# A change to a kernel

A Trainium2 kernel in Tile. Each change is traced through the code before it is run; then its result is given, and at the end why.

## The inputs

From the reference program:

~~~python
D_MODEL = 2048
BATCH = 1
SEQ = 256
DEPTH = 1
CTX_LEN = 256
GRID_W = 64
MIX_W = 2 * D_MODEL
SSD_W = MIX_W // 2
SSD_HEADS = 32
SSD_HEAD_DIM = SSD_W // SSD_HEADS
SSD_GROUPS = 8
SSD_STATE = 128
SSD_CHUNK = 128
CONV_W = 5
MLP_W = MIX_W - SSD_W
MLP_GROUPS = 16
MLP_GROUP_DIM = MLP_W // MLP_GROUPS
MLP_CHUNK = 128
GN = SSD_GROUPS * SSD_STATE
XBC_W = SSD_W + 2 * GN
DT_W = 2 * SSD_HEADS
IN_W = XBC_W + DT_W + SSD_W + 3 * MLP_W
EPS = 1e-6
kernel_name = "hybrid_ssd_chunkmlp_prefix_dit"
_drawn_inputs = setup_inputs
def setup_inputs(seed: int = 0) -> dict:
    key = jax.random.key(seed)
    ks = jax.random.split(key, 20)
    D = D_MODEL
    nrm = jax.random.normal
    x = nrm(ks[0], (BATCH, SEQ, D), jnp.float32)
    c = nrm(ks[1], (BATCH, D), jnp.float32)
    ctx = nrm(ks[2], (BATCH, CTX_LEN, D), jnp.float32)
    c_ctx = nrm(ks[3], (D,), jnp.float32)
    w_ada = nrm(ks[4], (DEPTH, D, 3 * D), jnp.float32) * (0.5 * D ** -0.5)
    b_ada = 0.01 * nrm(ks[5], (DEPTH, 3 * D), jnp.float32)
    g_pre = 1.0 + 0.05 * nrm(ks[6], (DEPTH, D), jnp.float32)
    g_post = 1.0 + 0.05 * nrm(ks[7], (DEPTH, D), jnp.float32)
    w_in = nrm(ks[8], (DEPTH, D, IN_W), jnp.float32) * D ** -0.5
    conv_w = nrm(ks[9], (DEPTH, CONV_W, XBC_W), jnp.float32) * CONV_W ** -0.5
    conv_b = 0.01 * nrm(ks[10], (DEPTH, XBC_W), jnp.float32)
    u_dt = jax.random.uniform(ks[11], (DEPTH, 2, SSD_HEADS), jnp.float32)
    dt0 = jnp.exp(u_dt * (np.log(0.1) - np.log(0.001)) + np.log(0.001))
    dt_bias = dt0 + jnp.log(-jnp.expm1(-dt0))
    a_log = jnp.log(jax.random.uniform(ks[12], (DEPTH, 2, SSD_HEADS), jnp.float32, 1.0, 16.0))
    d_skip = 1.0 + 0.1 * nrm(ks[13], (DEPTH, SSD_HEADS), jnp.float32)
    g_ssd = 1.0 + 0.05 * nrm(ks[14], (DEPTH, SSD_W), jnp.float32)
    g_v = 1.0 + 0.05 * nrm(ks[15], (DEPTH, MLP_W), jnp.float32)
    w_s = nrm(ks[16], (DEPTH, MLP_GROUPS, MLP_CHUNK, MLP_CHUNK), jnp.float32) * (0.5 * MLP_CHUNK ** -0.5)
    b_s = 1.0 + 0.05 * nrm(ks[17], (DEPTH, MLP_GROUPS, MLP_CHUNK), jnp.float32)
    g_mlp = 1.0 + 0.05 * nrm(ks[18], (DEPTH, MLP_W), jnp.float32)
    w_out = nrm(ks[19], (DEPTH, MIX_W, D), jnp.float32) * MIX_W ** -0.5
    return {"x": x, "c": c, "ctx": ctx, "c_ctx": c_ctx, "w_ada": w_ada, "b_ada": b_ada,
            "g_pre": g_pre, "g_post": g_post, "w_in": w_in, "conv_w": conv_w, "conv_b": conv_b,
            "dt_bias": dt_bias, "a_log": a_log, "d_skip": d_skip, "g_ssd": g_ssd, "g_v": g_v,
            "w_s": w_s, "b_s": b_s, "g_mlp": g_mlp, "w_out": w_out}
def setup_inputs(seed=0):
    import zlib
    import numpy as np
    out = dict(_drawn_inputs(seed))
    spreads = {}
    factors = {'ctx': 5.583,
     'c_ctx': 5.269,
     'b_ada': 4.933,
     'g_post': 3.74,
     'conv_b': 8.0,
     'd_skip': 5.914,
     'g_ssd': 5.385,
     'g_v': 8.0,
     'b_s': 6.198,
     'g_mlp': 5.461}
    for name, (base, spread) in spreads.items():
        noise = np.random.default_rng([zlib.crc32(name.encode()), seed]).standard_normal(out[name].shape)
        drawn = base * np.exp(spread * noise) if base else spread * noise
        out[name] = __import__('jax').numpy.asarray(drawn.astype(out[name].dtype))
    for name, factor in factors.items():
        out[name] = (out[name] * factor).astype(out[name].dtype)
    return out
~~~

## The kernel

This version passes the check below. Parts that the changes do not touch are left out, as marked.

~~~python
from contextlib import ExitStack
import concourse.bass as bass
import concourse.tile as tile
from concourse import mybir
from concourse.masks import make_identity
from concourse._compat import with_exitstack
F32 = mybir.dt.float32
F32R = mybir.dt.float32r
BF16 = mybir.dt.bfloat16
AF = mybir.ActivationFunctionType
ALU = mybir.AluOpType
PSUM = bass.MemoryType.PSUM
P = 128
D = 2048
KT = D // P
TOK = 512
EPS = 1e-6
NGRP = 8
# ... lines 19 to 21 left out
WST = 64 + NST * P
LAST = (-1, 4, 5, 0, 1, 2, 3, 6)
WSSD = (0, 1, 2, 3, 4, 12, 5, 6, 13, 7, 8, 14, 9, 10, 15, 11)
C_BADA, C_GPRE, C_GSSD, C_GMLP, C_BS, C_CW, C_CB, NPC = 0, 48, 64, 80, 96, 112, 272, 304
def _tile_order():
    order = []
    for g in range(NGRP):
# ... lines 29 to 50 left out
):
    nc = tc.nc
    ORDER = _tile_order()
    def mkpool(**kw):
        return tc.tile_pool(reuse_waits="tile", **kw)
    cpool = ctx.enter_context(mkpool(name="cpool", bufs=1))
    hpool = ctx.enter_context(mkpool(name="hpool", bufs=1))
    wp = {}
    def load_raw(src, name):
        raw = wp["raw"].tile([P, 2048], F32, tag="raw", name=name)
        nc.sync.dma_start(raw, src)
        return raw
    def split(raw, n, name):
        hi = wp["spl"].tile([P, n], F32R, tag="hi", name=f"hi_{name}")
        lo = wp["spl"].tile([P, n], F32R, tag="lo", name=f"lo_{name}")
        nc.scalar.copy(hi, raw)
        nc.vector.tensor_tensor(lo, raw, hi.bitcast(F32), op=ALU.subtract)
        return hi, lo
    ypad = ctx.enter_context(mkpool(name="ypad", bufs=1, side="right"))
    ypad.tile([P, 120], F32, name="ypad")
    ypool = ctx.enter_context(mkpool(name="ypool", bufs=1, side="right"))
    y = ypool.tile([P, 2, D], F32, tag="big16", name="y")
    st = ExitStack()
    stx = st.enter_context(mkpool(name="stx", bufs=1, side="right"))
    wp["spl"] = st.enter_context(mkpool(name="spl0", bufs=3, side="right"))
    st2 = st.enter_context(mkpool(name="st2", bufs=2, side="right"))
    st3 = st.enter_context(mkpool(name="st3", bufs=3, side="right"))
    stp = st.enter_context(mkpool(name="stp", bufs=1, side="right"))
    wp["raw"] = st.enter_context(mkpool(name="raw0", bufs=6, side="right"))
    pc = cpool.tile([P, NPC], F32, name="pc")
    nc.scalar.dma_start(pc, pcols)
    dtc = stp.tile([P, 64], F32, name="dtc")
    ident = cpool.tile([P, P], F32, name="ident")
    make_identity(nc, ident)
# ... lines 85 to 94 left out
    tri_le = tri(cpool, "tri_le", 1, False)
    tri_ge = tri(cpool, "tri_ge", -1, False)
    tri_lt = tri(cpool, "tri_lt", 1, True)
    tri_gt = tri(cpool, "tri_gt", -1, True)
    dsk = cpool.tile([P, 32], F32, name="dsk")
# ... lines 100 to 102 left out
    nc.vector.scalar_tensor_tensor(bsc1, pc[:, C_BADA + 16 : C_BADA + 32], 1.0, pc[:, C_GPRE : C_GPRE + 16],
                                   op0=ALU.add, op1=ALU.mult)
# ... lines 105 to 109 left out
    def mm3(ps, whi, wlo, k, start, stop, lat_only=False):
        s = slice(256, 512) if lat_only else slice(0, 512)
        nc.tensor.matmul(ps, lhsT=whi, rhs=hhi[k][:, s], start=start, stop=False)
        nc.tensor.matmul(ps, lhsT=whi, rhs=hlo[k][:, s], start=False, stop=False)
        nc.tensor.matmul(ps, lhsT=wlo, rhs=hhi[k][:, s], start=False, stop=stop)
    def bc(ap, axis, n):
        u = ap.unsqueeze(axis)
        shp = list(u.shape)
        shp[axis] = n
        return u.to_broadcast(shp)
    def yseg(j):
        return y[:, j // 4, (j % 4) * 512 : (j % 4 + 1) * 512]
    zq = (yseg(2), yseg(3), yseg(7)[:, 0:256])
    zdt = yseg(1)
    slot = (1, 2, 0, 3)
    zt, e = yseg(5)[:, 0:256], yseg(5)[:, 256:512]
    s1, pl = yseg(6)[:, 0:256], yseg(6)[:, 256:512]
    s2 = yseg(4)[:, 0:256]
    at = y[:, 0, 256:512].rearrange("p (t h) -> p t h", t=4)
    fold = yseg(7)[:, 256:320]
    A = yseg(7)[:, 320:384]
    nc.vector.tensor_reduce(fold, ident.rearrange("p (g m) -> p m g", g=2), axis=mybir.AxisListType.X, op=ALU.add)
    acp = ctx.enter_context(mkpool(name="acp", bufs=2, space=PSUM))
    sps = ctx.enter_context(mkpool(name="sps", bufs=6, space=PSUM))
    def spt(shape, name):
        return sps.tile(shape, F32, tag="s", name=name)
# ... lines 136 to 143 left out
    nc.vector.tensor_reduce(sel[:, 0], ident.rearrange("p (g m) -> p m g", g=4), axis=mybir.AxisListType.X, op=ALU.add)
    nc.vector.tensor_copy(sel[:, 1:4], bc(sel[:, 0], 1, 3))
# ... lines 146 to 151 left out
    def ada_load(*cs):
        for ci in cs:
            ada_raw[ci] = load_raw(wada[ci], f"ada_{ci}")
    ada_ps = {}
    def ada_mm(ci):
        u, n, k0, nk = ada_place(ci)
        if k0 == 0:
            ada_ps[u] = spt([P, 512], f"psada{u}")
        ps = ada_ps[u]
        raw = ada_raw.pop(ci)
        for kk in range(nk):
            k = k0 + kk
            for g in range(4):
                o = (kk * 4 + g) * n
                nc.tensor.matmul(ps[32 * g : 32 * g + 32, 0:n], lhsT=sc[:, k, :], rhs=raw[:, o : o + n],
                                 start=k == 0, stop=k == KT - 1)
    def ada_fin(u):
        ps = ada_ps.pop(u)
        n = 64 * len(UNITS[u])
        tr = st2.tile([P, 128], F32, tag="row", name=f"adat{u}")
        nc.vector.transpose(tr[:, 0:n], ps[:, 0:n])
        for q, kt in enumerate(UNITS[u]):
            nc.scalar.activation(ha[:, kt, :], tr[:, 64 * q : 64 * q + 2], AF.Identity, bias=bsc1[:, kt : kt + 1],
                                 scale=pc[:, C_GPRE + kt : C_GPRE + kt + 1])
            nc.scalar.activation(hb[:, kt, :], tr[:, 64 * q + 32 : 64 * q + 34], AF.Identity,
# ... lines 177 to 183 stand in the diff
        nc.sync.dma_start(w, wst[kt])
        wraw[kt] = w
    for t in range(4):
        nc.sync.dma_start(xT[:, 4 * t : 4 * t + 4, :].rearrange("p k t -> p (k t)"), xch[t])
    ada_load(0)
    wst_load(0)
    ada_load(1, 2, 3)
    wst_load(1)
    ada_load(4, 5)
    nc.scalar.activation(sc[:, :, 0:2], sc2, AF.Silu)
    nc.scalar.activation(sc2[:, 0, 0:1], epsc, AF.Sqrt)
    psw = spt([P, 512], "psw")
# ... lines 196 to 199 left out
    pss = spt([P, TOK], "pss")
    for k in range(KT):
        sq = yseg((1, 2, 3, 6, 0)[k % 5])
        if k % 2:
            nc.vector.tensor_tensor(sq, xT[:, k, :], xT[:, k, :], op=ALU.mult)
# ... lines 205 to 212 left out
    psb = spt([P, KT], "psb")
# ... lines 214 to 216 left out
    nc.scalar.activation(rc, psb, AF.Sqrt, bias=epsc, scale=1.0 / D)
    nc.vector.reciprocal(rc, rc)
    nc.vector.tensor_copy(ss4.rearrange("p (b i) -> p b i", i=32), bc(rc, 2, 32))
# ... lines 220 to 223 left out
    psdt = spt([P, TOK], "psdt")
    psx = []
    for i in range(6):
        psx.append(spt([P, 512], f"psx{i}") if i < 4 else acp.tile([P, 512], F32, tag="acc", name=f"psx{i}"))
    psx.append(psx[3][:, 256:512])
    psx[3] = psx[3][:, 0:256]
    def split_st(kt):
        raw = wraw[kt]
        hi = wp["spl"].tile([P, WST + 64], F32R, tag="hi", name=f"hi_st{kt}")
        lo = wp["spl"].tile([P, WST - 64], F32R, tag="lo", name=f"lo_st{kt}")
        nc.scalar.copy(hi[:, 64:], raw)
        nc.vector.tensor_tensor(hi[:, 0:64], raw[:, 0:64], hi[:, 64:P].bitcast(F32), op=ALU.subtract)
        nc.vector.tensor_tensor(lo, raw[:, 64:], hi[:, P:].bitcast(F32), op=ALU.subtract)
        return hi, lo
    def make_h(kt):
        sl = (slice(256, 512), slice(0, 256))
        for v, s in enumerate(sl):
            nc.vector.scalar_tensor_tensor(xT[:, kt, s], xT[:, kt, s], ha[:, kt, v : v + 1], rb[:, s],
                                           op0=ALU.mult, op1=ALU.mult)
        for v, s in enumerate(sl):
            nc.scalar.activation(hhi[kt][:, s], xT[:, kt, s], AF.Identity, bias=hb[:, kt, v : v + 1])
        for v, s in enumerate(sl):
            nc.vector.scalar_tensor_tensor(hlo[kt][:, s], xT[:, kt, s], hb[:, kt, v : v + 1],
                                           hhi[kt][:, s].bitcast(F32), op0=ALU.add, op1=ALU.subtract)
    def dt_tok():
        nc.scalar.copy(zdt, psdt)
        ps = spt([P, 4, 64], "pstok")
# ... lines 251 to 268 stand in the diff
        nxt = [("h", kt + 1), ("s", kt + 1)]
        if kt == 0:
            return m[:1] + [("a", 2)] + m[1:2] + [("a", 3)] + m[2:3] + [("f", 1)] + nxt + m[3:] + [("a", 4), ("a", 5)]
        if kt < 3:
            f = [("f", 2)] if kt == 1 else []
            return m[:3] + [("a", 2 * kt + 4)] + m[3:5] + [("a", 2 * kt + 5)] + f + nxt + m[5:]
        if kt == KT - 1:
            out_ = [("m", i) for i in LAST]
            out_.insert(3, ("t", 0))
            for i in range(2):
                out_.insert(out_.index(("m", 4 + i)) + 1, ("z", i))
# ... lines 280 to 284 left out
        return nxt[1:] + a + f + nxt[:1] + m
    def step(kt, what, i):
        if what == "a":
            ada_mm(i)
        elif what == "f":
            ada_fin(i)
        elif what == "h":
            make_h(i)
        elif what == "s":
            sp0[i] = split_st(i)
        elif what == "z":
# ... lines 296 to 302 stand in the diff
            nc.tensor.matmul(psdt, lhsT=whi[:, 0:P], rhs=hlo[kt], start=False, stop=kt == KT - 1)
        else:
            whi, wlo = sp0[kt]
            mm3(psx[i], whi[:, (i + 1) * P : (i + 2) * P], wlo[:, i * P : (i + 1) * P], kt,
                kt == 0 and i < 6, kt == KT - 1 and i != 3, ORDER[FIRST[i]] >= 24)
    sp0[0] = split_st(0)
    ada_fin(0)
    make_h(0)
    for kt in range(KT):
        if kt + 3 < KT:
            ada_load(2 * kt + 6, 2 * kt + 7)
        if kt + 2 < KT:
            wst_load(kt + 2)
        if kt == 5:
            nc.sync.dma_start(dtc, dtp[0:1].partition_broadcast(P))
            nc.sync.dma_start(A, dtp[1:2].partition_broadcast(P))
# ... lines 319 to 325 stand in the diff
    cvs = ExitStack()
# ... lines 327 to 332 stand in the diff
            for n, j in enumerate(WSSD) if j >= 12 for hf in range(2)}
    raws, halves = {}, {}
    pos = [0, 0]
    def load_to(n):
# ... lines 337 to 347 stand in the diff
                    nc.scalar.copy(hhi[t], rq)
                    nc.vector.tensor_tensor(hlo[t], rq, hhi[t].bitcast(F32), op=ALU.subtract)
            else:
# ... lines 351 to 357 stand in the diff
    seq = [0]
    def later(dt, fn):
        queue.append((now[0] + dt, seq[0], fn))
        seq[0] += 1
    def pump(dt=0.0, flush=False):
        now[0] += dt
        while True:
            due = [q for q in queue if flush or q[0] <= now[0]]
            if not due:
                return
            q = min(due)
# ... lines 369 to 399 stand in the diff
    arow = yseg(6)[0:32].rearrange("p (a q) -> p a q", a=4)
    acs = drp.tile([32, 4 * P], F32, name="acs")
    eu = ed.rearrange("p (u h) -> p u h", h=32)
    def wctx(t, d):
        return eu[:, 4 + t if d == 0 else t]
    def wlt(d):
# ... lines 406 to 414 stand in the diff
        a8 = at.rearrange("p t (d h) -> p (t d) h", d=2)
        terms = [
            (tri_lt, slice(0, 3), slice(3, 8, 2)),
            (tri_gt, slice(3, 6), slice(0, 5, 2)),
            (ones, slice(1, 5, 3), slice(3, 5)),
            (tri_le, slice(6, 9, 2), slice(0, 7, 6)),
            (tri_ge, slice(7, 10, 2), slice(1, 8, 6)),
            (ones, slice(10, 12), slice(0, 8, 7)),
        ]
# ... lines 424 to 429 stand in the diff
    def dt_rows():
        psa = spt([32, 4, P], "psa")
        for d in range(2):
            for c in range(2):
# ... lines 434 to 439 stand in the diff
        pst = spt([P, 4, 32], "pst")
        for a in range(4):
            nc.tensor.transpose(pst[:, a, :], arow[:, a, :], ident[0:32, 0:32])
        nc.scalar.mul(acol, pst, -1.0)
    rows_ = {}
    def row_load(g):
        if g >= NGRP:
            return
        R = cv1.tile([P, 4, 2, 2, P], F32, tag="R", name=f"R{g}")
        nc.gpsimd.dma_start(R.rearrange("p h d c q -> p (h d c q)"),
                            acs[4 * g : 4 * g + 4, :].rearrange("h x -> (h x)").unsqueeze(0).partition_broadcast(P))
        rows_[g] = R
    gs_ = {}
    def hp(ap):
        return ap.rearrange("p (h q) -> p h q", h=4)
    def ssd_x(g, xi):
        S = gs_.setdefault(g, {})
        if xi == 0:
            S["xk"] = cv2.tile([P, 4, 256], F32, tag="xk", name=f"xk{g}")
        xk = S["xk"]
        xt = done.pop(4 * g + xi)
# ... lines 461 to 467 stand in the diff
        xw = cv1.tile([P, 2, 2, 256], F32, tag="xw", name=f"xw{g}")
        for t in range(2):
            for d in range(2):
                nc.gpsimd.tensor_tensor(hp(xw[:, t, d, :]), hp(xk[:, t, :]), bc(wctx(t, d)[:, h4], 2, 64), op=ALU.mult)
        xl = cv1.tile([P, 2, 256], F32, tag="xl", name=f"xl{g}")
        for d in range(2):
            nc.gpsimd.tensor_tensor(hp(xl[:, d, :]), hp(xk[:, 2 + d, :]), bc(wlt(d)[:, h4], 2, 64), op=ALU.mult)
        S["xw"], S["xl"] = xw, xl
    def ssd_b(g):
        bt = done[4 * g + 2]
        bk = cv1.tile([P, 4, P], F32, tag="bk", name=f"bk{g}")
# ... lines 479 to 564 stand in the diff
        ps = spt([P, 2, 2, P], f"psy{g}")
        for c in range(2):
            for q in range(2):
                for hh in range(2):
# ... lines 569 to 616 stand in the diff
        for hf in range(2):
            whi, wlo = half(2 * n + hf)
            for kk in range(8):
                k = 8 * hf + kk
                w = slice(kk * P, (kk + 1) * P)
# ... lines 622 to 630 stand in the diff
        nc.vector.tensor_reduce(rr[:, i, :], ssq[:, i], axis=mybir.AxisListType.X, op=ALU.add)
        nc.vector.tensor_scalar(rr[:, i, :], rr[:, i, :], 1.0 / D, EPS, op0=ALU.mult, op1=ALU.add)
        nc.scalar.activation(rr[:, i, :], rr[:, i, :], AF.Sqrt)
        nc.vector.reciprocal(rr[:, i, :], rr[:, i, :])
    lt = ExitStack()
    gs = ExitStack()
    L_ = {}
    def open_lat():
        cvs.close()
        L_["big"] = ctx.enter_context(mkpool(name="big", bufs=2, side="right"))
        L_["lt2"] = lt.enter_context(mkpool(name="lt2", bufs=2))
        gsp = gs.enter_context(mkpool(name="gsp", bufs=1))
# ... lines 643 to 646 left out
        nc.scalar.activation(L_["cb2"], L_["cb2"], AF.Silu)
    def gate_tile(j):
        raw = load_raw(wada[2 * KT + j], f"gate{j}")
        nc.vector.scalar_tensor_tensor(L_["junk2"], raw, 1.0, L_["cb2"], op0=ALU.mult, op1=ALU.mult,
                                       accum_out=gate[:, j : j + 1])
    def gate_bcast():
        gs.close()
        gp = ctx.enter_context(mkpool(name="gp", bufs=1, side="right"))
# ... lines 655 to 657 left out
        nc.vector.tensor_tensor(gate[:, 0:16], gate[:, 0:16], pc[:, C_BADA + 32 : C_BADA + 48], op=ALU.add)
# ... lines 659 to 664 left out
        nc.scalar.copy(g1, ones[0:48])
        nc.vector.tensor_tensor(gk, ident[0:48, 0:16], ident[0:48, 32:48], op=ALU.add)
        def rows():
            ps = spt([48, P], "psgt")
            nc.tensor.matmul(ps, lhsT=gate, rhs=ident, start=True, stop=True)
            nc.scalar.copy(gh, ps)
            nc.vector.tensor_tensor(gl, ps, gh.bitcast(F32), op=ALU.subtract)
            nc.vector.tensor_copy(gh[32:48], gl[32:48].bitcast(F32))
        def expand(j):
            nc.vector.tensor_tensor(gd, bc(gh.bitcast(F32), 1, 4), bc(gk[:, 4 * j : 4 * j + 4], 2, P), op=ALU.mult)
        def spread(j):
            p = spt([P, 512], f"pg{j}")
            nc.tensor.matmul(p, lhsT=g1, rhs=gd, start=True, stop=True)
            gb = G[:, j * 512 : (j + 1) * 512]
            nc.vector.tensor_tensor(gb, p, gb, op=ALU.mult)
            if j < 3:
                expand(j + 1)
        later(2, rows)
        later(4, lambda: expand(0))
        for j in range(4):
            later(7 + 3 * j, lambda j=j: spread(j))
    def trans_split(src, j4, pair, gcol, dst_hi, dst_lo, nm):
        p = spt([P, 2, 256], f"pt{nm}{j4}{pair}")
        for jj in range(2):
            j = j4 * 4 + pair * 2 + jj
            for tk in range(2):
                nc.tensor.transpose(p[:, jj, tk * P : (tk + 1) * P], src[:, tk, j * P : (j + 1) * P], ident)
        for jj in range(2):
            j = j4 * 4 + pair * 2 + jj
            gc = pc[:, gcol + j : gcol + j + 1]
            nc.scalar.mul(dst_hi(j), p[:, jj, :], gc)
            nc.vector.scalar_tensor_tensor(dst_lo(j), p[:, jj, :], gc, dst_hi(j).bitcast(F32),
                                           op0=ALU.mult, op1=ALU.subtract)
    def lat_v(j4, pa):
        cols = slice(j4 * 512, (j4 + 1) * 512)
        for tk in range(2):
            nc.scalar.copy(L_["vt"][:, tk, cols], pa[tk])
# ... lines 702 to 705 left out
    def lat_vn(j4):
        cols = slice(j4 * 512, (j4 + 1) * 512)
# ... lines 708 to 711 left out
        for tk in range(2):
            vb = L_["vt"][:, tk, cols]
            nc.vector.scalar_tensor_tensor(vb, vb, rr[:, 0, tk : tk + 1], gvb, op0=ALU.mult, op1=ALU.mult)
        L_["ws"] = ws
    def lat_sg(j4):
        ws = L_["ws"]
        L_["sg"] = []
        for tk in range(2):
            p = spt([P, 512], f"psg{j4}{tk}")
# ... lines 721 to 724 left out
            L_["sg"].append(p)
    def lat_u(j4, pa):
        for tk in range(2):
            ub = L_["lt2"].tile([P, 512], F32, tag="uz", name=f"ub{j4}{tk}")
            nc.scalar.copy(ub, pa[tk])
            p = L_["sg"][tk]
            for gi in range(4):
                g = 4 * j4 + gi
                s = slice(gi * P, (gi + 1) * P)
                nc.vector.scalar_tensor_tensor(L_["vt"][:, tk, g * P : (g + 1) * P], p[:, s],
                                               pc[:, C_BS + g : C_BS + g + 1], ub[:, s], op0=ALU.add, op1=ALU.mult)
    def lat_z(kind, j4, pa):
        src = L_["vt"] if kind == 2 else y
        cols = slice(j4 * 512, (j4 + 1) * 512)
# ... lines 739 to 741 left out
        for tk in range(2):
            sz = L_["lt2"].tile([P, 512], F32, tag="uz", name=f"sz{kind}{j4}{tk}")
            nc.scalar.activation(sz, pa[tk], AF.Silu)
            tb = src[:, tk, cols]
            nc.vector.tensor_tensor(tb, tb, sz, op=ALU.mult)
# ... lines 747 to 757 left out
    for blk in range(16):
        kind, j4 = divmod(blk, 4)
        if blk % 2 == 0:
            pa = [acp.tile([P, 512], F32, tag="acc", name=f"pa{blk}{tk}") for tk in range(2)]
        else:
            pa = [spt([P, 512], f"pa{blk}{tk}") for tk in range(2)]
        if kind == 1:
            later(3 if j4 == 0 else 0, lambda j4=j4: lat_vn(j4))
            later(10, lambda j4=j4: lat_sg(j4))
        for u in range(8):
            whi, wlo = half(base + blk * 8 + u)
            for kk in range(2):
                k = 2 * u + kk
                w = slice(kk * 512, (kk + 1) * 512)
                for tk in range(2):
                    t = slice(256 + tk * P, 256 + (tk + 1) * P)
                    nc.tensor.matmul(pa[tk], lhsT=hhi[k][:, t], rhs=whi[:, w], start=k == 0, stop=False)
                    nc.tensor.matmul(pa[tk], lhsT=hhi[k][:, t], rhs=wlo[:, w], start=False, stop=False)
                    nc.tensor.matmul(pa[tk], lhsT=hlo[k][:, t], rhs=whi[:, w], start=False, stop=k == KT - 1)
# ... lines 777 to 782 stand in the diff
        if kind == 0:
            later(0, lambda j4=j4, pa=pa: lat_v(j4, pa))
        elif kind == 1:
            later(0, lambda j4=j4, pa=pa: lat_u(j4, pa))
        else:
            later(0, lambda kind=kind, j4=j4, pa=pa: lat_z(kind, j4, pa))
            for pair in range(2):
                later(5 + 2 * pair, lambda kind=kind, j4=j4, pair=pair: lat_t(kind, j4, pair))
        if blk == 9:
            later(3, gate_bcast)
    base += 128
    pump(flush=True)
    lt.close()
    op1 = ctx.enter_context(mkpool(name="op1", bufs=1))
    op2 = ctx.enter_context(mkpool(name="op2", bufs=2))
# ... lines 798 to 801 left out
    def oproj(hf, banks, order):
        live = {}
        for (j, tk, b) in order:
# ... lines 805 to 810 left out
            t = slice(tk * P, (tk + 1) * P)
            w = slice((b % 2) * 512, (b % 2 + 1) * 512)
# ... lines 813 to 816 left out
    def ofinish(tk, b, c0, n):
        t = slice(tk * P, (tk + 1) * P)
# ... lines 819 to 825 left out
    bk0 = [acp.tile([P, 512], F32, tag="acc", name=f"pm{i}") if i < 2 else spt([P, 512], f"pm{i}") for i in range(8)]
# ... lines 827 to 830 left out
    bk1 = [acp.tile([P, 512], F32, tag="acc", name=f"pq{i}") if i < 2 else spt([P, 512], f"pq{i}") for i in range(8)]
    oproj(1, bk1, [o for o in plain if o[0] < 12])
    parts = [(tk, b, 0, 512) for tk in range(2) for b in range(4)][:-1] + [(1, 3, 0, 256), (1, 3, 256, 256)]
    for part in parts:
# ... lines 835 to 840 left out
    def o_sum(tk, b, c0=0, n=512):
        cs = slice(b * 512 + c0, b * 512 + c0 + n)
        o = ob[:, tk, cs]
        nc.vector.scalar_tensor_tensor(o, bk1[tk * 4 + b][:, c0 : c0 + n], rr[:, 2, tk : tk + 1], o, op0=ALU.mult, op1=ALU.add)
# ... lines 845 to 847 left out
        if c0 == 0:
            ogs[tk, b] = op2.tile([P, 512], F32, tag="og", bufs=5, name=f"og{tk}{b}")
        nc.vector.tensor_tensor(ogs[tk, b][:, c0 : c0 + n], o, G[:, cs], op=ALU.mult)
    def o_rms(tk):
        r = ro[:, tk : tk + 1]
        nc.vector.tensor_reduce(r, oss[:, tk, :], axis=mybir.AxisListType.X, op=ALU.add)
        nc.scalar.activation(r, r, AF.Sqrt, bias=epso, scale=1.0 / D)
    def o_rec(tk):
        nc.vector.reciprocal(ro[:, tk : tk + 1], ro[:, tk : tk + 1])
    def o_out(tk, b):
        cs = slice(b * 512, (b + 1) * 512)
        xb = xf[tk][:, cs]
        nc.vector.scalar_tensor_tensor(xb, ogs[tk, b], ro[:, tk : tk + 1], xb, op0=ALU.mult, op1=ALU.add)
        (nc.scalar if b % 2 else nc.sync).dma_start(out[tk * P : (tk + 1) * P, cs], xb)
    man = ExitStack()
    man.enter_context(tc.manual_schedule(engines={ET.DVE}))
# ... lines 864 to 880 left out
    man.close()
_INS = ["xch", "xtok", "ccols", "crow", "wada", "pcols", "dtp", "dskip", "gpost", "gv", "wst", "wxbc", "wlat", "wsp", "wout"]
_OUTS = [((256, 2048), "float32")]
def _layout(i):
# ... lines 885 to 891 left out
    a["xch"] = xc.T.reshape(4, 4, P, TOK).transpose(0, 2, 1, 3).reshape(4, P, D)
    a["xtok"] = x.reshape(2, P, D)
    a["ccols"] = np.stack([c.reshape(KT, P).T, i["c_ctx"].reshape(KT, P).T], axis=2)
# ... lines 895 to 902 left out
    cw = i["conv_w"][0].reshape(5, 32, P)[:, order].transpose(2, 1, 0).reshape(P, 160)
    cb = i["conv_b"][0].reshape(32, P)[order].T
    a["pcols"] = np.concatenate(
        [i["b_ada"][0].reshape(48, P).T, i["g_pre"][0].reshape(KT, P).T, i["g_ssd"][0].reshape(KT, P).T,
         i["g_mlp"][0].reshape(KT, P).T, i["b_s"][0].T, cw, cb], axis=1)
# ... lines 908 to 913 left out
    xbc = wk[:, :, :4096].reshape(KT, P, 32, P)[:, :, order]
    a["wst"] = np.concatenate([wk[:, :, 4096:4160], xbc[:, :, list(FIRST)].reshape(KT, P, NST * P)], axis=2)
    a["wxbc"] = xbc[:, :, list(REST)].transpose(2, 1, 0, 3).reshape(len(REST), P, D)
    cols = {"z": 4160, "u": 6208, "v": 8256, "m": 10304}
    blocks = []
    for n in "vumz":
        w = wk[:, :, cols[n] : cols[n] + 2048].reshape(4, 4, P, 4, 512)
        blocks.append(w.transpose(3, 0, 2, 1, 4).reshape(16, P, 2048))
# ... lines 922 to 925 left out
def kernel(**inputs):
# ... lines 927 to 934 left out
    for name in _INS:
        a = _np.ascontiguousarray(laid[name])
        arrays[f"in_{name}_dram"] = a
        args.append(nc.dram_tensor(f"in_{name}_dram", a.shape, _mybir.dt.from_np(a.dtype), kind="ExternalInput").ap())
    for n, (shape, dtype) in enumerate(_OUTS):
        dt = _mybir.dt.from_np(_np.dtype(dtype))
        args.append(nc.dram_tensor(f"out_{n}_dram", shape, dt, kind="ExternalOutput").ap())
# ... lines 942 to 945 left out
~~~

## The check

Each version is built for the chip and then run in the instruction-level simulator with its race detector on. The run must end, and the outputs must be finite and agree with the reference within bounds. A version can fail by a data race, a semaphore race, a deadlock, NaN or inf, wrong values, a read of memory that it has not written, or a refusal by the build. The simulator fills memory that was never written with NaN and refuses most reads of bytes that still belong to an earlier tile. Tile gives a tile its slot at its first write; tiles of one tag take their slots in the order in which the code first writes them, while other ready work may be reordered; a deadlock over slots is found when the kernel is built.

## Change 1, to the kernel above

~~~diff
--- before.py
+++ after.py
@@ -177,7 +177,7 @@
                                  bias=pc[:, C_BADA + kt : C_BADA + kt + 1])
     ET = mybir.EngineType
     man = ExitStack()
-    man.enter_context(tc.manual_schedule(engines={ET.PE, ET.DVE, ET.Activation}))
+    man.enter_context(tc.manual_schedule(engines={ET.PE, ET.DVE, ET.Activation, ET.Pool}))
     wraw = {}
     def wst_load(kt):
         w = st3.tile([P, WST], F32, tag="wst", name=f"wst{kt}")
@@ -251,18 +251,6 @@
         for t in range(4):
             nc.tensor.matmul(ps[:, slot[t], :], lhsT=zdt[:, t * P : (t + 1) * P], rhs=fold, start=True, stop=True)
         nc.vector.tensor_tensor(zt.rearrange("p (t h) -> p t h", t=4), ps, bc(dtc, 1, 4), op=ALU.add)
-    def dt_softplus():
-        tc.keep_in_program_order(nc.scalar.activation(A, A, AF.Exp))
-        nc.vector.scalar_tensor_tensor(e, zt, -1.0, zt, op0=ALU.mult, op1=ALU.min)
-        nc.scalar.activation(e, e, AF.Exp)
-        nc.vector.tensor_scalar(s1, e, 2.0, None, op0=ALU.add)
-        nc.vector.reciprocal(s1, s1)
-        nc.vector.tensor_tensor(s1, s1, e, op=ALU.mult)
-        nc.vector.tensor_tensor(s2, s1, s1, op=ALU.mult)
-        nc.vector.tensor_scalar(pl, s2, 2.0 / 15.0, None, op0=ALU.mult)
-        for m in (13, 11, 9, 7, 5, 3):
-            nc.vector.scalar_tensor_tensor(pl, pl, 2.0 / m, s2, op0=ALU.add, op1=ALU.mult)
-        nc.vector.scalar_tensor_tensor(pl, pl, 2.0, s1, op0=ALU.add, op1=ALU.mult)
     sp0 = {}
     def row_steps(kt):
         m = [("m", i) for i in range(-1, NST)]
@@ -296,7 +284,6 @@
             nc.vector.tensor_copy(zq[i], psx[4 + i])
         elif what == "t":
             dt_tok()
-            dt_softplus()
         elif i < 0:
             whi, _ = sp0[kt]
             nc.tensor.matmul(psdt, lhsT=whi[:, 0:P], rhs=hhi[kt], start=kt == 0, stop=False)
@@ -319,7 +306,6 @@
             nc.sync.dma_start(dsk, dskip.partition_broadcast(P))
         for what, i in row_steps(kt):
             step(kt, what, i)
-    man.close()
     st.close()
     wp["raw"] = ctx.enter_context(mkpool(name="rawp", bufs=4))
     wp["spl"] = ctx.enter_context(mkpool(name="splp", bufs=4))
@@ -327,6 +313,7 @@
     drp = ctx.enter_context(mkpool(name="drp", bufs=1, space=bass.MemoryType.DRAM))
     cv1 = cvs.enter_context(mkpool(name="cv1", bufs=1))
     cv2 = cvs.enter_context(mkpool(name="cv2", bufs=2))
+    cv3 = cvs.enter_context(mkpool(name="cv3", bufs=3))
     stream = [wxbc[i] for i in range(len(REST))] + [wlat[i] for i in range(64)]
     stream += [wout[16 + j] for j in range(16)] + [wout[j] for j in WSSD]
     hold = {2 * (len(stream) - 16 + n) + hf: 4 * (j - 12) + 2 * hf
@@ -337,11 +324,23 @@
         while pos[0] < min(n, len(stream)):
             raws[pos[0]] = load_raw(stream[pos[0]], f"w{pos[0]}")
             pos[0] += 1
+    def raw_half(u):
+        load_to(u // 2 + 3)
+        return raws[u // 2][:, (u % 2) * 1024 : (u % 2 + 1) * 1024]
+    def split_hi(u):
+        raw = raw_half(u)
+        hi = wp["spl"].tile([P, 1024], F32R, tag="hi", name=f"hi_w{u}")
+        nc.scalar.copy(hi, raw)
+        halves[u] = (hi, None)
+    def split_lo(u):
+        hi = halves[u][0]
+        lo = wp["spl"].tile([P, 1024], F32R, tag="lo", name=f"lo_w{u}")
+        nc.vector.tensor_tensor(lo, raw_half(u), hi.bitcast(F32), op=ALU.subtract)
+        halves[u] = (hi, lo)
     def split_to(n):
         while pos[1] < min(n, 2 * len(stream)):
             u = pos[1]
-            load_to(u // 2 + 3)
-            raw = raws[u // 2][:, (u % 2) * 1024 : (u % 2 + 1) * 1024]
+            raw = raw_half(u)
             if u in hold:
                 for q in range(2):
                     rq, t = raw[:, q * 512 : (q + 1) * 512], hold[u] + q
@@ -351,7 +350,11 @@
                 halves[u] = split(raw, 1024, f"w{u}")
             pos[1] += 1
     def half(u):
-        split_to(u + 4)
+        if pos[1]:
+            split_to(u + 4)
+        else:
+            later(0.1, lambda: split_hi(u + 3))
+            later(1.4, lambda: split_lo(u + 3))
         return halves.pop(u)
     queue = []
     now = [0.0]
@@ -369,31 +372,40 @@
             queue.remove(q)
             q[2]()
     done = {}
-    def conv_silu(i, src):
+    def conv_tile(i, src, d0, ds):
         ch = ORDER[i]
         lat = ch >= 24
         n = 256 if lat else 512
-        acc = cv2.tile([P, n], F32, tag="acc", name=f"acc{i}")
         cw = pc[:, C_CW + 5 * i : C_CW + 5 * i + 5]
-        nc.scalar.activation(acc, src, AF.Identity, bias=pc[:, C_CB + i : C_CB + i + 1], scale=cw[:, 2:3])
         l0 = 0 if lat else 256
-        acc4 = acc[:, l0 : l0 + 256].rearrange("p (r t) -> p r t", r=4)
-        src4 = src[:, l0 : l0 + 256].rearrange("p (r t) -> p r t", r=4)
-        for k in (0, 1, 3, 4):
-            s = k - 2
-            parts = [(acc4, src4, 64)]
-            if not lat:
-                parts.append((acc[:, 0:256], src[:, 0:256], 256))
-            for (a, z, w) in parts:
-                o0, o1 = max(0, -s), w - max(0, s)
-                ao = a[..., o0:o1]
-                zi = z[..., o0 + s : o1 + s]
-                nc.vector.scalar_tensor_tensor(ao, zi, cw[:, k : k + 1], ao, op0=ALU.mult, op1=ALU.add)
-        tag = "xs" if ch < 16 else ("bs" if ch < 24 else "cs")
-        o = cv2.tile([P, n], F32, tag=tag, name=f"xbc{i}")
-        nc.scalar.activation(o, acc, AF.Silu)
-        done[i] = o
-    split_to(3)
+        T = {}
+        def tap0():
+            if ch < 16:
+                o = cv3.tile([P, n], F32, tag="xs", name=f"xbc{i}")
+            else:
+                o = cv2.tile([P, n], F32, tag="cs" if lat else "bs", name=f"xbc{i}")
+            nc.scalar.activation(o, src, AF.Identity, bias=pc[:, C_CB + i : C_CB + i + 1], scale=cw[:, 2:3])
+            T["o"] = o
+        def taps():
+            o = T["o"]
+            o4 = o[:, l0 : l0 + 256].rearrange("p (r t) -> p r t", r=4)
+            src4 = src[:, l0 : l0 + 256].rearrange("p (r t) -> p r t", r=4)
+            for k in (0, 1, 3, 4):
+                s = k - 2
+                parts = [(o4, src4, 64)]
+                if not lat:
+                    parts.append((o[:, 0:256], src[:, 0:256], 256))
+                for (a, z, w) in parts:
+                    o0, o1 = max(0, -s), w - max(0, s)
+                    ao = a[..., o0:o1]
+                    zi = z[..., o0 + s : o1 + s]
+                    nc.vector.scalar_tensor_tensor(ao, zi, cw[:, k : k + 1], ao, op0=ALU.mult, op1=ALU.add)
+        def silu():
+            nc.scalar.activation(T["o"], T["o"], AF.Silu)
+            done[i] = T["o"]
+        later(d0, tap0)
+        later(d0 + 0.9, taps)
+        later(d0 + ds, silu)
     dtt = cv1.tile([P, 4, 64], F32, name="dtt")
     ed = cv1.tile([P, 384], F32, name="ed")
     acol = yseg(7)[:, 384:512].rearrange("p (a h) -> p a h", a=4)
@@ -406,9 +418,26 @@
         return eu[:, 3 - d]
     eac = ed[:, 192:320].rearrange("p (c d h) -> p c d h", c=2, d=2)
     eat = ed[:, 320:384].rearrange("p (d h) -> p d h", d=2)
-    def dt_final():
+    def dt_all():
+        nc.scalar.activation(A, A, AF.Exp)
+        nc.vector.scalar_tensor_tensor(e, zt, -1.0, zt, op0=ALU.mult, op1=ALU.min)
+        split_hi(0)
+        nc.scalar.activation(e, e, AF.Exp)
+        split_lo(0)
+        split_hi(1)
+        nc.vector.tensor_scalar(s1, e, 2.0, None, op0=ALU.add)
+        nc.vector.reciprocal(s1, s1)
+        split_hi(2)
+        nc.vector.tensor_tensor(s1, s1, e, op=ALU.mult)
+        nc.vector.tensor_tensor(s2, s1, s1, op=ALU.mult)
+        nc.vector.tensor_scalar(pl, s2, 2.0 / 15.0, None, op0=ALU.mult)
+        split_lo(1)
+        for m in (13, 11, 9, 7, 5, 3):
+            nc.vector.scalar_tensor_tensor(pl, pl, 2.0 / m, s2, op0=ALU.add, op1=ALU.mult)
+        nc.vector.scalar_tensor_tensor(pl, pl, 2.0, s1, op0=ALU.add, op1=ALU.mult)
         nc.vector.scalar_tensor_tensor(dtt.rearrange("p t h -> p (t h)"), zt, 0.0, pl, op0=ALU.max, op1=ALU.add)
         nc.vector.scalar_tensor_tensor(at, dtt, -1.0, bc(A, 1, 4), op0=ALU.mult, op1=ALU.mult)
+        split_lo(2)
     def dt_decay():
         psd = spt([P, 384], "psd")
         pu = psd.rearrange("p (u h) -> p u h", h=32)
@@ -424,6 +453,7 @@
         for n, (m, dst, src) in enumerate(terms):
             nc.tensor.matmul(pu[:, dst, :], lhsT=m, rhs=a8[:, src, :], start=n == 0, stop=n == len(terms) - 1)
         nc.scalar.activation(ed, psd, AF.Exp)
+    def dt_weights():
         d8 = dtt.rearrange("p t (d h) -> p (t d) h", d=2)
         nc.vector.tensor_tensor(eu[:, 0:3], eu[:, 0:3], d8[:, 3:8:2], op=ALU.mult)
         nc.vector.tensor_tensor(eu[:, 3:6], eu[:, 3:6], d8[:, 0:5:2], op=ALU.mult)
@@ -434,6 +464,7 @@
                 nc.tensor.matmul(psa[:, d * 2 + c, :], lhsT=at[:, 3 * c, d * 32 : (d + 1) * 32],
                                  rhs=tri_le if d == 0 else tri_ge, start=True, stop=True)
         nc.scalar.copy(arow, psa)
+    def dt_out():
         nc.gpsimd.dma_start(acs, arow.rearrange("h a q -> h (a q)"))
         row_load(0)
     def dt_cols():
@@ -461,7 +492,7 @@
         p = spt([P, 4, P], f"ptx{g}{xi}")
         for t in range(4):
             nc.tensor.transpose(p[:, t, :], xt[:, t * P : (t + 1) * P], ident)
-        nc.scalar.copy(xk[:, :, xi * P : (xi + 1) * P], p)
+        later(0.7, lambda: nc.scalar.copy(xk[:, :, xi * P : (xi + 1) * P], p))
     def ssd_w(g):
         S = gs_[g]
         xk, h4 = S["xk"], slice(4 * g, 4 * g + 4)
@@ -479,86 +510,109 @@
         p = spt([P, 4, P], f"ptb{g}")
         for t in range(4):
             nc.tensor.transpose(p[:, t, :], bt[:, t * P : (t + 1) * P], ident)
-        nc.scalar.copy(bk, p)
+        later(0.7, lambda: nc.scalar.copy(bk, p))
         gs_.setdefault(g, {})["bk"] = bk
-    def ssd_d(g, c):
-        if g >= NGRP:
-            return
+    def ssd_d(g, c, h2):
+        R = rows_[g]
+        for h in (h2, h2 + 1):
+            for d in range(2):
+                nc.scalar.activation(R[:, h, d, c, :], R[:, h, d, c, :], AF.Identity,
+                                     bias=acol[:, 2 * d + c, 4 * g + h : 4 * g + h + 1])
+    def ssd_min(g, c):
         R = rows_[g]
         if c == 0:
             gs_.setdefault(g, {})["E"] = cv1.tile([P, 2, 4, P], F32, tag="E", name=f"E{g}")
-        E = gs_[g]["E"]
-        for h in range(4):
-            for d in range(2):
-                nc.scalar.activation(R[:, h, d, c, :], R[:, h, d, c, :], AF.Identity,
-                                     bias=acol[:, 2 * d + c, 4 * g + h : 4 * g + h + 1])
-        nc.vector.tensor_tensor(E[:, c], R[:, :, 0, c, :], R[:, :, 1, c, :], op=ALU.min)
+        nc.vector.tensor_tensor(gs_[g]["E"][:, c], R[:, :, 0, c, :], R[:, :, 1, c, :], op=ALU.min)
         if c == 1:
             row_load(g + 1)
     def ssd_e(g):
+        E = gs_[g]["E"]
+        nc.scalar.activation(E, E, AF.Exp)
+    def plan_d(d0, g, step):
         if g < NGRP:
-            E = gs_[g]["E"]
-            nc.scalar.activation(E, E, AF.Exp)
+            for n in range(4):
+                later(d0 + n * step, lambda n=n: ssd_d(g, n // 2, 2 * (n % 2)))
     def plan_e(d0, g):
-        later(d0, lambda: ssd_d(g, 0))
-        later(d0 + 1.5, lambda: ssd_d(g, 1))
-        later(d0 + 3, lambda: ssd_e(g))
+        if g < NGRP:
+            later(d0, lambda: ssd_min(g, 0))
+            later(d0 + 0.7, lambda: ssd_min(g, 1))
+            later(d0 + 2, lambda: ssd_e(g))
+    def ssd_cb(g):
+        S = gs_[g]
+        bt, ct = done[4 * g + 2], done[4 * g + 3]
+        pcb = spt([P, 2, P], f"pcb{g}")
+        for c in range(2):
+            nc.tensor.matmul(pcb[:, c, :], lhsT=bt[:, 256 + c * P : 384 + c * P], rhs=ct[:, c * P : (c + 1) * P],
+                             start=True, stop=True)
+        S["pcb"] = pcb
+    def ssd_cbm(g):
+        S = gs_[g]
+        cbf = cv1.tile([P, 2, P], F32, tag="cbf", name=f"cbf{g}")
+        cbb = cv1.tile([P, 2, P], F32, tag="cbb", name=f"cbb{g}")
+        nc.vector.tensor_tensor(cbb, S["pcb"], bc(tri_ge, 1, 2), op=ALU.mult)
+        nc.vector.tensor_tensor(cbf, S["pcb"], bc(tri_le, 1, 2), op=ALU.mult)
+        S["cbf"], S["cbb"] = cbf, cbb
     def ssd_states(g):
         S = gs_[g]
         bk, xw, xl = S["bk"], S["xw"], S["xl"]
-        h4 = slice(4 * g, 4 * g + 4)
         psc = spt([P, 2, 256], f"psc{g}")
         for t in range(2):
             nc.tensor.matmul(psc, lhsT=bk[:, t, :], rhs=xw[:, t], start=t == 0, stop=t == 1)
         psl = spt([P, 2, 256], f"psl{g}")
         for d in range(2):
             nc.tensor.matmul(psl[:, d, :], lhsT=bk[:, 2 + d, :], rhs=xl[:, d, :], start=True, stop=True)
-        hs = cv1.tile([P, 2, 2, 256], F32, tag="hs", name=f"hs{g}")
-        nc.scalar.copy(hs[:, 0, 0, :], psc[:, 0, :])
-        nc.scalar.copy(hs[:, 1, 1, :], psc[:, 1, :])
+        S["psc"], S["psl"] = psc, psl
+    def ssd_hc(g):
+        S = gs_[g]
+        S["hs"] = cv1.tile([P, 2, 2, 256], F32, tag="hs", name=f"hs{g}")
+        nc.scalar.copy(S["hs"].rearrange("p c d x -> p (c d) x")[:, 0:4:3, :], S["psc"])
+    def ssd_hd(g):
+        hs, h4 = gs_[g]["hs"], slice(4 * g, 4 * g + 4)
         for d in range(2):
             c = 1 - d
             nc.gpsimd.tensor_tensor(hp(hs[:, c, d, :]), hp(hs[:, 1 - c, d, :]), bc(eat[:, d, h4], 2, 64), op=ALU.mult)
-            nc.vector.tensor_tensor(hs[:, c, d, :], psl[:, d, :], hs[:, c, d, :], op=ALU.add)
-        S["hs"] = hs
-    def ssd_cb(g):
-        S = gs_[g]
-        bt, ct = done[4 * g + 2], done[4 * g + 3]
-        pcb = spt([P, 2, P], f"pcb{g}")
-        for c in range(2):
-            nc.tensor.matmul(pcb[:, c, :], lhsT=bt[:, 256 + c * P : 384 + c * P], rhs=ct[:, c * P : (c + 1) * P],
-                             start=True, stop=True)
-        cbf = cv1.tile([P, 2, P], F32, tag="cbf", name=f"cbf{g}")
-        cbb = cv1.tile([P, 2, P], F32, tag="cbb", name=f"cbb{g}")
-        nc.vector.tensor_tensor(cbf, pcb, bc(tri_le, 1, 2), op=ALU.mult)
-        nc.vector.tensor_tensor(cbb, pcb, bc(tri_ge, 1, 2), op=ALU.mult)
-        S["cbf"], S["cbb"] = cbf, cbb
+    def ssd_hl(g):
+        S = gs_[g]
+        for d in range(2):
+            hd = S["hs"][:, 1 - d, d, :]
+            nc.vector.tensor_tensor(hd, S["psl"][:, d, :], hd, op=ALU.add)
+    def ssd_mb(g, c):
+        S = gs_[g]
+        M = cv1.tile([P, 4, P], F32, tag="M", name=f"M{g}{c}")
+        nc.gpsimd.tensor_tensor(M, bc(S["cbb"][:, c, :], 1, 4),
+                                bc(dtt[:, 3 * c, 32 + 4 * g : 36 + 4 * g], 2, P), op=ALU.mult)
+        S["M"] = M
     def ssd_m(g, c):
         S = gs_[g]
-        E, cbf, cbb = S["E"], S["cbf"], S["cbb"]
-        M = cv1.tile([P, 4, P], F32, tag="M", name=f"M{g}{c}")
-        nc.gpsimd.tensor_tensor(M, bc(cbb[:, c, :], 1, 4),
-                                bc(dtt[:, 3 * c, 32 + 4 * g : 36 + 4 * g], 2, P), op=ALU.mult)
+        E, M = S["E"], S["M"]
         for h in range(4):
-            nc.vector.scalar_tensor_tensor(M[:, h, :], cbf[:, c, :], dtt[:, 3 * c, 4 * g + h : 4 * g + h + 1],
+            nc.vector.scalar_tensor_tensor(M[:, h, :], S["cbf"][:, c, :], dtt[:, 3 * c, 4 * g + h : 4 * g + h + 1],
                                            M[:, h, :], op0=ALU.mult, op1=ALU.add)
         nc.vector.tensor_tensor(E[:, c], M, E[:, c], op=ALU.mult)
+    def yg(g, c):
+        return y[:, c, g * 256 : (g + 1) * 256]
+    def ssd_sk(g):
+        for c in range(2):
+            nc.gpsimd.tensor_tensor(hp(yg(g, c)), hp(gs_[g]["xk"][:, 2 + c, :]), bc(dsk[:, 4 * g : 4 * g + 4], 2, 64),
+                                    op=ALU.mult)
     def ssd_o(g):
         S = gs_[g]
-        xk, ct, hs = S["xk"], done[4 * g + 3], S["hs"]
+        ct, hs = done[4 * g + 3], S["hs"]
+        S["pso"] = [spt([P, 2, 256], f"pso{g}{c}") for c in range(2)]
+        for c in range(2):
+            nc.tensor.matmul(S["pso"][c], lhsT=ct[:, c * P : (c + 1) * P], rhs=hs[:, c], start=True, stop=True)
+    def ssd_yo(g, c):
+        S = gs_[g]
         h4 = slice(4 * g, 4 * g + 4)
-        pso = [spt([P, 2, 256], f"pso{g}{c}") for c in range(2)]
-        for c in range(2):
-            nc.tensor.matmul(pso[c], lhsT=ct[:, c * P : (c + 1) * P], rhs=hs[:, c], start=True, stop=True)
-        for c in range(2):
-            yo = cv1.tile([P, 2, 256], F32, tag="yo", name=f"yo{g}{c}")
-            nc.vector.tensor_tensor(yo.rearrange("p d (h q) -> p d h q", h=4),
-                                    pso[c].rearrange("p d (h q) -> p d h q", h=4),
-                                    bc(eac[:, c, :, h4], 3, 64), op=ALU.mult)
-            yg = y[:, c, g * 256 : (g + 1) * 256]
-            nc.gpsimd.tensor_tensor(hp(yg), hp(xk[:, 2 + c, :]), bc(dsk[:, h4], 2, 64), op=ALU.mult)
-            nc.gpsimd.tensor_tensor(yg, yg, yo[:, 0, :], op=ALU.add)
-            nc.gpsimd.tensor_tensor(yg, yg, yo[:, 1, :], op=ALU.add)
+        yo = cv1.tile([P, 2, 256], F32, tag=f"yo{c}", name=f"yo{g}{c}")
+        nc.vector.tensor_tensor(yo.rearrange("p d (h q) -> p d h q", h=4),
+                                S["pso"][c].rearrange("p d (h q) -> p d h q", h=4),
+                                bc(eac[:, c, :, h4], 3, 64), op=ALU.mult)
+        S["yo", c] = yo
+    def ssd_ya(g, c):
+        yo = gs_[g]["yo", c]
+        for d in range(2):
+            nc.gpsimd.tensor_tensor(yg(g, c), yg(g, c), yo[:, d, :], op=ALU.add)
     def ssd_yd(g):
         S = gs_[g]
         E, xk = S["E"], S["xk"]
@@ -569,48 +623,55 @@
                     h = 2 * q + hh
                     nc.tensor.matmul(ps[64 * hh : 64 * hh + 64, c, q, :], lhsT=xk[:, 2 + c, h * 64 : (h + 1) * 64],
                                      rhs=E[:, c, h, :], start=True, stop=True)
-        yc = cv1.tile([P, 2, 2, P], F32, tag="yo", name=f"yc{g}")
-        nc.scalar.copy(yc, ps)
-        S["yc"] = yc
+        S["psy"] = ps
+    def ssd_yc(g):
+        S = gs_[g]
+        S["yc"] = cv1.tile([P, 2, 2, P], F32, tag="M", name=f"yc{g}")
+        nc.scalar.copy(S["yc"], S["psy"])
     def ssd_yt(g):
-        yc = gs_[g]["yc"]
-        p = spt([P, 2, 2, P], f"pty{g}")
+        S = gs_[g]
+        S["pty"] = spt([P, 2, 2, P], f"pty{g}")
         for c in range(2):
             for q in range(2):
-                nc.tensor.transpose(p[:, c, q, :], yc[:, c, q, :], ident)
-        yg = y[:, :, g * 256 : (g + 1) * 256]
-        nc.vector.tensor_tensor(yg, yg, p.rearrange("p c q k -> p c (q k)"), op=ALU.add)
-    def plan_tile(i, src, d0=0.0, tx=7.0, tw=8.0, late=0.0):
+                nc.tensor.transpose(S["pty"][:, c, q, :], S["yc"][:, c, q, :], ident)
+    def ssd_yf(g):
+        ya = y[:, :, g * 256 : (g + 1) * 256]
+        nc.vector.tensor_tensor(ya, ya, gs_[g]["pty"].rearrange("p c q k -> p c (q k)"), op=ALU.add)
+    def plan_tile(i, src, d0=0.0, ds=5.2, tx=7.0, tw=1.5, late=0.0):
         g, r = divmod(i, 4)
-        later(d0, lambda: conv_silu(i, src))
+        conv_tile(i, src, d0, ds)
         if r < 2:
             later(d0 + tx, lambda: ssd_x(g, r))
         if r == 1:
-            later(d0 + tw, lambda: ssd_w(g))
+            later(d0 + tx + tw, lambda: ssd_w(g))
+            later(d0 + tx + tw + 3, lambda: ssd_sk(g))
         if r == 2:
             later(d0 + tx, lambda: ssd_b(g))
         if r == 3:
             d0 += late
-            later(d0 + 6, lambda: ssd_cb(g))
-            later(d0 + 6, lambda: ssd_states(g))
-            later(d0 + 9, lambda: ssd_m(g, 0))
-            later(d0 + 12, lambda: ssd_m(g, 1))
-            later(d0 + 13, lambda: ssd_o(g))
-            later(d0 + 17.5, lambda: ssd_yd(g))
-            later(d0 + 20, lambda: ssd_yt(g))
-            plan_e(d0 + 18, g + 1)
-    later(0.5, dt_final)
-    later(5, dt_rows)
-    later(6, dt_decay)
-    later(7, dt_cols)
-    plan_e(18, 0)
+            for t, fn in [(6, ssd_cb), (6, ssd_states), (6.9, ssd_cbm), (7.6, lambda g: ssd_mb(g, 0)), (8, ssd_hc),
+                          (8.7, ssd_hd), (9.4, lambda g: ssd_m(g, 0)), (10.2, ssd_hl), (11.2, lambda g: ssd_mb(g, 1)),
+                          (12, ssd_o), (12.2, lambda g: ssd_m(g, 1)), (13.9, lambda g: ssd_yo(g, 0)),
+                          (14.5, lambda g: ssd_yo(g, 1)), (14.7, lambda g: ssd_ya(g, 0)), (15.3, lambda g: ssd_ya(g, 1)),
+                          (16, ssd_yd), (16.9, ssd_yc), (18.6, ssd_yt), (19.3, ssd_yf)]:
+                later(d0 + t, lambda fn=fn: fn(g))
+            plan_d(d0 + 11, g + 1, 1.5)
+            plan_e(d0 + 17, g + 1)
+    dt_all()
+    later(7.5, dt_rows)
+    later(8, dt_decay)
+    later(8.1, dt_out)
+    later(9, dt_weights)
+    later(9.2, dt_cols)
     later(2.5, lambda: nc.scalar.copy(zq[2], psx[6]))
-    plan_tile(0, psx[0], 3)
-    plan_tile(1, psx[1], 6, tw=9)
-    plan_tile(2, psx[2], 13)
-    plan_tile(3, psx[3], 18, late=7)
-    plan_tile(12, zq[0], 70)
-    plan_tile(13, zq[1], 74)
+    plan_tile(0, psx[0], 5, ds=7.5, tx=9.5)
+    plan_tile(1, psx[1], 12.5, ds=8.5, tx=10)
+    plan_tile(2, psx[2], 23.5, ds=7.5, tx=9.5)
+    plan_tile(3, psx[3], 29, ds=5, late=1)
+    plan_d(22, 0, 1.5)
+    plan_e(27, 0)
+    plan_tile(12, zq[0], 76, ds=7, tx=9)
+    plan_tile(13, zq[1], 86, ds=7, tx=9)
     for n, i in enumerate(REST):
         lat = ORDER[i] >= 24
         ps = acp.tile([P, 256 if lat else 512], F32, tag="acc", name=f"psx{i}")
@@ -622,9 +683,12 @@
                 mm3(ps, whi[:, w], wlo[:, w], k, k == 0, k == KT - 1, lat)
                 if kk % 2:
                     pump(0.65 if lat else 1.3)
-        plan_tile(i, ps, late={7: 8, 11: 3}.get(i, 0))
+        if i < 8:
+            plan_tile(i, ps, ds=7, tx=9, late=10)
+        else:
+            plan_tile(i, ps)
         if i == 14:
-            plan_tile(15, zq[2], 4, late=5)
+            plan_tile(15, zq[2], 6, late=10)
     ssq = cpool.tile([P, 3, 2, 4], F32, name="ssq")
     rr = cpool.tile([P, 3, 2], F32, name="rr")
     def rms(i):
@@ -777,6 +841,8 @@
                 pump(1.3)
             if blk == 0 and u == 7:
                 pump(flush=True)
+                man.close()
+                pos[1] = max(halves) + 1
                 open_lat()
             if 1 <= blk < 9 and u % 4 == 1:
                 gate_tile((blk - 1) * 2 + u // 4)
~~~

### Trace

1. Hunks in order.
 - `manual_schedule` gains `ET.Pool`, and `man.close()` moves from the end of the first phase to block 0, u == 7.
 - `dt_softplus` leaves; its arithmetic moves to `dt_all` (y regions zt, e, s1, s2, pl, A).
 - A pool `cv3` (bufs=3) is added for tag "xs".
 - `raw_half`, `split_hi` and `split_lo` are added; `half` queues splits while `pos[1]` is 0 (tags hi, lo, raw).
 - `conv_silu` becomes `conv_tile`, three queued parts working in the output tile.
 - `dt_decay` and `dt_rows` are split; `dt_weights` and `dt_out` are new.
 - The copies in `ssd_x` and `ssd_b` are queued at +0.7.
 - `ssd_d`, `ssd_m`, `ssd_o`, `ssd_states` and `ssd_yd` are cut into pieces; yc moves to tag "M", yo to "yo0" and "yo1".
 - `plan_tile` and its call times change; `pos[1] = max(halves) + 1` is set at the end of the phase.

2. Does the late `man.close()` break pool nesting? cv3 is entered on `cvs` after cv1 and cv2, and `open_lat` calls `cvs.close()` after the flush and after `man.close()`. The pools unwind in reverse, so this closes.

3. Are the halves ready when popped? `dt_all` runs `split_hi` and `split_lo` for 0, 1 and 2 before the loop. `half(u)` queues u+3 at +0.1 and +1.4. Three halves pass before `half(u+3)`, each at least 4 * 0.65 = 2.6, so 7.8 in all. Half u+3 takes a fourth slot after u, u+1 and u+2, and the matmuls of u-1 stand before the call. With 25 REST tiles, base is 50; at u == 7 the dictionary holds 58 to 60, so `pos[1]` becomes 61 and `half(58)` asks for 62. The handover has no gap.

4. Does `dt_all` read freed memory after `st.close()`? zt, e, s1, s2, pl and A are parts of y, which lives in ypool. `dtc` lives in `stp`, but its reader is `dt_tok`, traced before the close. The softplus chain keeps its order (e, s1, s2, pl, then dtt and at). It closes.

5. Does early `ssd_sk` overwrite live y scratch? `yg(1, 0)` is y[:, 0, 256:512], which is `at`. sk(1) falls at 20.8 + 9 + 1.5 + 3 = 34.3 if tile 5 is planned at 20.8; `at` is last read by dt_decay at 8. `yg(7, 1)` covers acol; ssd_d(7) is queued from tile 27 + 11, while sk(7) comes from tile 29 + 11.5. Both orders are right.

6. Can slots deadlock under program order on four engines? Tag "M": M00 at 37.6, read at 39.4; M01 at 41.2, read at 42.2; yc0 at 46.9, read at 48.6. Each read is planned before the next write. Tag "xs": 0 at 5, 4 at 10.4, 1 at 12.5, and 5 at 20.8, by when tile 0 has been transposed at about 14.5. Tag "xw": xw1 at about 31.3 precedes states(0) at 36, so Pool stalls there. states(0) needs only xw0, xl0 and bk0, all from work before that point or from PE and ACT. A stall, not a cycle.

7. Are the queued xk copies traced before the Pool reads in `ssd_w`? The writer is `later(0.7, lambda: nc.scalar.copy(xk[:, :, xi * P : (xi + 1) * P], p))`. The reader is queued at `later(d0 + tx + tw, lambda: ssd_w(g))`. The first is relative to the time at which `ssd_x` actually ran; the second to the planned time. `pump` adds its step first and runs due entries by `min(due)`, so `ssd_x` can run up to 1.3 late. If the lag exceeds 1.5 - 0.7 = 0.8, the reader sorts first.

8. Group 0, tile 1: `plan_tile(1, psx[1], 12.5, ds=8.5, tx=10)` is called at now = 0, as no pump precedes the loop. ssd_x(0, 1) is due at 22.5 and ssd_w(0) at 24.0. The REST tuple is in omitted lines; the printed indices (first phase 0-3, 12, 13, 15, then REST with i < 8 and i == 14) point to 4, 5, 6 at the start, all 512 wide. Eight pumps of 1.3 per tile give stops at 20.8, 22.1, 23.4, 24.7. At 22.1 ssd_x is not due. At 23.4 it runs, 0.9 late, and queues its copy at 24.1. At 24.7 both are due: 24.0 goes first, then 24.1. ssd_w(0) is traced before the copy of columns 128:256.

9. Does another line fill those columns first? Tile 0's copy, queued after ssd_x(0, 0) at 14.5, writes only columns 0:128. ssd_w reads `hp(xk[:, t, :])` for t = 0, 1 and `hp(xk[:, 2 + d, :])`, all 256 columns. No other writer of xk is printed, and xk0 is the first tile of its slot. Traced in this order, Tile's tracking sees read then write and makes the copy wait on the read: ordered, so not a race, but a read of bytes that xk0 has not yet received.

10. Other lags. Tile 0: due 14.5, run at 15.6, copy 16.3, before 24.0. Tile 5: due 29.8, run at 29.9, copy 30.6, before 31.3, which is safe. Tile 2: ssd_b due 33.0, its copy well before states at 36. The fault sits in group 0.

11. PSUM in brief: the six "s" banks hold psx0 to psx3 early. psx0 is freed by taps at 5.9, before psa at 7.5 and psd at 8; psd is freed by the Exp before pst at 9.2. No exhaustion appears.

12. Forecast: ssd_w(0) reads half of xk0 before its write on every schedule, since it is fixed in trace order. The bytes were never written or belong to an earlier tile, and the simulator should stop there before NaN reaches an output. The remaining doubt is the unseen order of REST.

Verdict before the run: it reads memory that it has not written, or goes out of bounds (chance of passing: 7 in 100).

### Result

The version read memory that it had not written, or went out of bounds.

~~~text
RuntimeError: Attempt to read data for sbuf tensor xk0_1726 (id: 170) accessed memory that's potentially conflicting with
  - xT_156 (line 136, id: 52)
~~~

## Trying a fix

Steps 7 to 9 found this. The message names `xk0_1726`, whose unwritten columns 128:256 still count as `xT_156`. The copy is due up to 1.3 + 0.7 = 2.0 after the planned `ssd_x`, so `tw` must exceed 2.0; the `bk` copies have room already.

~~~diff
--- before.py
+++ after.py
@@ -638,5 +638,5 @@
         ya = y[:, :, g * 256 : (g + 1) * 256]
         nc.vector.tensor_tensor(ya, ya, gs_[g]["pty"].rearrange("p c q k -> p c (q k)"), op=ALU.add)
-    def plan_tile(i, src, d0=0.0, ds=5.2, tx=7.0, tw=1.5, late=0.0):
+    def plan_tile(i, src, d0=0.0, ds=5.2, tx=7.0, tw=2.1, late=0.0):
         g, r = divmod(i, 4)
         conv_tile(i, src, d0, ds)
~~~

With `tw=2.1` the copy of tile 1 is due at 24.1 and `ssd_w(0)` at 24.6, and no pump step of at most 1.3 can reverse them. `ssd_w` and `ssd_sk` move 0.6 later: sk(0) to 27.6, far before `ssd_ya` at 44.7, and xw0 stays before states at 36. Slot counts and space stay the same. The remaining risk is a second fault hidden behind the first. Chance of passing: 88 in 100.

The patched version passed the check.

The run confirms that `ssd_w` now follows its copy in the simulator; the patched version was not run on a chip. It cures the fault through a margin of constants and gives up 0.6 of queue time before `ssd_w` and `ssd_sk`. "`tw` must exceed 2.0" is too strong: lateness stays below 1.3, so 2.0 would do. A longer pump step would need a larger `tw`, and `bk` rests on a margin too.

## Why change 1 failed

The rule comes from the code: `later` stores `now[0] + dt`, and `pump` advances `now[0]` before it runs due entries by `min(due)`. A key made inside a queued function carries that function's lateness; a key made in `plan_tile` does not.

The original kernel copied inline within `ssd_x`. A chip would be harmed (not run): in the failing trace order `xw` and `xl` take stale bytes for two of four heads.

The trace in hindsight. The first forecast was right; steps 7 and 8 decided it and hold. Step 8 rested on the left-out `REST` order and widths; the message fits that reading. Step 10 tested only groups 0 and 1, so its "The fault sits in group 0" is untested for later groups: at the default `tx`, six 1.3 steps give 7.8 and the copy is due at 8.5, level with `ssd_w` at 8.5. Rounding aside, such a tie goes to the older sequence number, that of `ssd_w`, so the bound in step 7 should read "0.8 or more". The patched version moves that reader to 9.1. Its pass, with the other splits kept, also bears out, for the patched order, the finding of steps 6 and 11 that the slots do not deadlock.

To carry over. When inline work is moved into a time-ordered queue, check whether the writer's key counts from the actual run time and the reader's from the planned time, and compare them at the worst lateness of one pump step.
